# A change to a kernel

A Trainium2 kernel in raw Bass. Each change is traced through the code before it is run; then its result is given, and at the end why.

## The inputs

From the reference program:

~~~python
D_MODEL = 1024
BATCH = 1
SEQ = 512
DEPTH = 2
MIX_WIDTH = D_MODEL // 2
RET_HEADS = 4
RET_V_DIM = MIX_WIDTH // RET_HEADS
RET_QK_DIM = RET_V_DIM // 2
RET_CHUNK = 128
SC_WIDTH = MIX_WIDTH
SC_KERNEL = 3
CF_WIDTH = MIX_WIDTH
CF_KERNEL = 31
N_BRANCH = 3
D_FF = int(round(8 * D_MODEL / 3 / 256)) * 256
FFN_KERNEL = 3
ROPE_BASE = 10000.0
EPS = 1e-6
IN_SIZES = [RET_HEADS * RET_QK_DIM, RET_HEADS * RET_QK_DIM, MIX_WIDTH, MIX_WIDTH,
            SC_WIDTH, SC_WIDTH, SC_WIDTH, CF_WIDTH, CF_WIDTH, N_BRANCH * D_MODEL]
IN_WIDTH = sum(IN_SIZES)
CHUNK = 64
GM_WIDTH = 1024
GM_GROUPS = 4
GM_BLOCK = 128
MLA_HEADS = 8
MLA_NOPE = 128
MLA_ROPE = 64
MLA_VDIM = 128
MLA_QK_DIM = MLA_NOPE + MLA_ROPE
MLA_Q_RANK = 384
MLA_KV_RANK = 256
MLA_WIDTH = MLA_HEADS * MLA_VDIM
ROPE_THETA = 10000.0
Q_BLOCK = 128
LRU_WIDTH = 1280
LRU_BLOCKS = 16
LRU_BW = LRU_WIDTH // LRU_BLOCKS
LRU_C = 8.0
CONV_W = 4
N_IN = sum(IN_SIZES_2)
_drawn_inputs = setup_inputs
def setup_inputs(seed=0):
    out = dict(first_inputs(seed))
    for name, value in second_inputs(seed + 1).items():
        if name != "x":
            out[name + "_2"] = value
    return out
def setup_inputs(seed=0):
    import zlib
    import numpy as np
    out = dict(_drawn_inputs(seed))
    spreads = {}
    factors = {'cf_ln_b': 6.903,
     'pre_norm_g_2': 3.065,
     'gm_ln_g_2': 8.0,
     'gm_ln_b_2': 8.0,
     'gm_bs_2': 7.64,
     'mla_q_norm_g_2': 8.0,
     'mla_kv_norm_g_2': 8.0,
     'lru_conv_b_2': 22.772,
     'lru_b_a_2': 64.0,
     'lru_b_x_2': 64.0,
     'post_norm_g_2': 4.797}
    for name, (base, spread) in spreads.items():
        noise = np.random.default_rng([zlib.crc32(name.encode()), seed]).standard_normal(out[name].shape)
        drawn = base * np.exp(spread * noise) if base else spread * noise
        out[name] = __import__('jax').numpy.asarray(drawn.astype(out[name].dtype))
    for name, factor in factors.items():
        out[name] = (out[name] * factor).astype(out[name].dtype)
    return out
~~~

## The kernel

This version passes the check below. Parts that the changes do not touch are left out, as marked.

~~~python
from contextlib import ExitStack
import concourse.bass as bass
import numpy as np
from concourse import mybir
F32 = mybir.dt.float32
F32R = mybir.dt.float32r
ALU = mybir.AluOpType
ACT = mybir.ActivationFunctionType
AX_X = mybir.AxisListType.X
P = 128
S = 512
NT = S // P
EPS = 1e-6
# ... lines 14 to 68 left out
        A, L = "w_in_2", l + 2
# ... lines 70 to 128 left out
    at, out = 0, {}
# ... lines 130 to 158 left out
ZB_AT = (17, 26, 19, 28, 29, 30, 31, 67)
# ... lines 160 to 167 left out
    def up(self, *events):
        self.n += self.step
        for e in events:
            Signal.value[e] = (self.sem, self.n)
        return self.sem, self.step
def at(*event):
    return Signal.value.get(event, (None, 0))
# ... lines 175 to 178 left out
    def wait_ge(self, sem, value):
        pass
# ... lines 181 to 183 left out
    def wait_ge(self, sem, value):
        assert sem is not None and value > 0, "a wait for what nothing signals"
        if self.past.get(id(sem), 0) < value:
            self.past[id(sem)] = value
            self.e.wait_ge(sem, value)
class Banks:
    def __init__(self):
        self.turn, self.held, self.tile, self.of = 0, set(), [None] * 8, {}
    def take(self, key, hold=False):
        while self.turn in self.held:
            self.turn = (self.turn + 1) % 8
        b = self.turn
        self.turn = (b + 1) % 8
        if hold:
            self.held.add(b)
        before, self.tile[b], self.of[key] = self.tile[b], key, b
        return b, before
    def let_go(self, key):
        self.held.discard(self.of[key])
    def take_from(self, key, old, hold=False):
# ... lines 204 to 206 left out
        before, self.tile[b], self.of[key] = self.tile[b], key, b
# ... lines 208 to 234 left out
    for L in (0, 1):
# ... lines 236 to 241 left out
    for L in (2, 3):
# ... lines 243 to 270 left out
def build(nc, x_in, wst, vec, cst, tab, gmb, gains_in, out):
    ctx = ExitStack()
    with ctx:
# ... lines 274 to 289 left out
        ps = ctx.enter_context(nc.psum_tensor("ps", [P, 8, S], F32))
# ... lines 291 to 298 left out
        def F(i, n=1):
            return view("f", F32, i * S, n * S)
        def R(i):
            return view("h", F32R, 0, 16 * S)[:, i * S:(i + 1) * S] if i < 16 else view("r", F32R, i * S, S)
# ... lines 303 to 319 left out
        def stat(t):
            return small(4 + t)
# ... lines 322 to 333 left out
        def vec1(L, name, n=0):
            return vt[:, L % 2, V1[name] + n:]
        def vec2(L, name, n=0):
# ... lines 337 to 339 left out
        group_done = Signal(sem("s_group_done"))
        hi_cut, lo_cut = (Signal(sem(n)) for n in ("s_hi_cut", "s_lo_cut"))
        act_tile, act_hi, act_square = (Signal(sem(n)) for n in ("s_act_tile", "s_act_hi", "s_act_square"))
        dve_tile, dve_lo, dve_tap, dve_col = (Signal(sem(n)) for n in ("s_dve_tile", "s_dve_lo", "s_dve_tap",
# ... lines 344 to 362 left out
        def tensor(e, w):
            def take(key, hold=False):
                b, before = banks.take(key, hold)
                if before is not None:
                    w.wait_ge(*at("free", before))
                return ps[:, b, :]
# ... lines 369 to 372 left out
            def mm(o, a, b, start, stop):
                return e.matmul(o, a, b, start=start, stop=stop, skip_group_check=True)
# ... lines 375 to 396 left out
            def spread_sum(key, i, wait):
# ... lines 398 to 402 left out
                mm(o, ones_r[:, :], R(lo), False, True).then_inc(*group_done.up(("done", key)))
            def small_step(what, L=None, i=None, j=None):
                if what == "ret_turn":
# ... lines 406 to 410 left out
                    last.then_inc(*group_done.up(("done", ("rt", L, i))))
# ... lines 412 to 428 left out
            def early_second(B):
                for a in range(2):
                    for name in EARLY[B]:
# ... lines 432 to 436 left out
                        if a:
                            banks.let_go(name)
                            last.then_inc(*group_done.up(("done", name), ("closed", NAME[name])))
                banks.turn = banks.of["tr", B, 2, 0]
            def turn_rows(B, t):
                H = ROWS_T[B][2 if t < 3 else 1]
                for a in range(2):
# ... lines 444 to 449 left out
                    last.then_inc(*group_done.up(("done", key)))
            def rows_by(B, t, n, ks, xs, h, l, cols, last_k, closes=None):
# ... lines 452 to 457 left out
                if ends:
                    last.then_inc(*group_done.up(*ends))
# ... lines 460 to 513 left out
            def gate_proj(L, b, g, p, ys, ready, first=0, kind="one"):
# ... lines 515 to 519 left out
                for j in range(8):
# ... lines 521 to 525 left out
                    if kind == "pair":
# ... lines 527 to 535 left out
                        last.then_inc(*group_done.up(("done", key), *closes))
                    else:
                        ks = 8 if len(ys) == 8 else 5
                        o = None
                        for k0 in range(0, len(ys), ks):
# ... lines 541 to 548 left out
                            last.then_inc(*group_done.up(("closed", NAME[name]), *ends))
            def mixer1(L):
# ... lines 551 to 558 left out
                for c in range(4):
                    slot(f"{L}/v{c}")
                    h, l = weights(f"{L}/v{c}")
                    for t in range(NT):
# ... lines 563 to 567 left out
                        if c == 3:
                            closes = (("closed", NAME[f"{L}/v3"]),) if t == NT - 1 else ()
                            last.then_inc(*group_done.up(("done", ("v", L, t)), *closes))
                        elif t == NT - 1:
                            last.then_inc(*group_done.up(("closed", NAME[f"{L}/v{c}"])))
                def retained(h):
# ... lines 574 to 581 left out
                    last.then_inc(*group_done.up(("done", ("o", L, h))))
                    if h:
                        small_step("ret_turn", L, h - 1)
                for h in range(4):
# ... lines 586 to 590 left out
                    for i in range(NT):
                        o, key = take(("qk", L, h, i)), R(K_AT[h])[:, i * P:(i + 1) * P]
                        mm(o[:, 0:S - P * i], key, R(QH_AT[h])[:, i * P:S], True, False)
                        mm(o[:, 0:S - P * i], key, R(QL_AT[h])[:, i * P:S], False, True).then_inc(
# ... lines 595 to 611 left out
            def mixer2(L):
# ... lines 613 to 618 left out
                for p in range(2):
                    slot(f"{L}/qr{p}")
                    h, l = weights(f"{L}/qr{p}")
                    for j in range(2):
# ... lines 623 to 627 left out
                        last.then_inc(*group_done.up(("done", ("qr", L, 2 * p + j)), *closes))
                for n in range(2):
                    h, l = weights(f"{L}/vb{n}")
                    for t in range(NT):
# ... lines 632 to 638 left out
                        last.then_inc(*group_done.up(("done", ("vb", L, n, t)), *closes))
                def heads(h):
                    hi, lo = weights(f"{L}/qk{h}")
                    o = take(("qn", L, h))
                    group(o, hi, lo, [k * P for k in range(3)], qs).then_inc(*group_done.up(("done", ("qn", L, h))))
# ... lines 644 to 650 left out
                def scores(h):
# ... lines 652 to 656 left out
                    for i in range(NT):
                        n = (i + 1) * P
                        b = slice(i * P, n)
                        o = take(("s", L, h, i))
                        three(o[:, 0:n], R(55)[:, b], R(56)[:, b], R(57)[:, 0:n], R(58)[:, 0:n], True, False)
                        mm(o[:, 0:n], qr[:, b], kr_h[:, 0:n], False, False)
                        mm(o[:, 0:n], qr[:, b], kr_l[:, 0:n], False, True).then_inc(
                            *group_done.up(("done", ("s", L, h, i))))
                def turn(h):
                    for a, ms in enumerate(((0,), (1,), (2, 3))):
                        o = take(("pt", L, h, a))
                        c = 0
                        for m in ms:
                            for i in range(m, NT):
# ... lines 671 to 673 left out
                        last.then_inc(*group_done.up(("done", ("pt", L, h, a))))
                def values(h):
                    o = take(("ob", L, h))
                    for a in range(3):
                        w.wait_ge(*at("turned", L, h, a))
                    for t in range(NT):
                        w.wait_ge(*at("vb", L, h // 4, t))
                        last = mm(o[:, t * P:S], F(47 + 4 * (h // 4) + t)[:, (h % 4) * P:(h % 4 + 1) * P],
                                  prob(h % 2)[:, TRI[t]:TRI[t] + S - t * P], t == 0, t == NT - 1)
                    last.then_inc(*group_done.up(("done", ("ob", L, h))))
                def last_gate(some):
                    name = f"{L}/zb7"
                    h, l = weights(name)
                    if some[0] == 0:
                        take(name)
                    last = group(bank(name), h, l, [k * P for k in some], [xs[k] for k in some], some[0] == 0, some[-1] == 7)
                    if some[-1] == 7:
                        last.then_inc(*group_done.up(("done", name), ("closed", NAME[name])))
                heads(0)
                scores(0)
                for h in range(8):
                    if h < 7:
                        heads(h + 1)
                    else:
                        last_gate(range(0, 6))
                    turn(h)
                    if h < 7:
                        scores(h + 1)
                    else:
                        last_gate(range(6, 8))
                    values(h)
                for n in range(2):
                    o = [take(("va", L, n, t)) for t in range(NT)]
                    for c in range(4):
                        name = f"{L}/va{n}_{c}"
                        h, l = weights(name)
                        for t in range(NT):
                            ts = slice(t * P, (t + 1) * P)
                            for i in range(2):
                                k = 2 * c + i
                                last = three(o[t], R(k)[:, ts], R(8 + k)[:, ts], h[:, i * S:(i + 1) * S],
                                             l[:, i * S:(i + 1) * S], k == 0, k == 7)
                            closes = (("closed", NAME[name]),) if t == NT - 1 else ()
                            if c == 3:
                                last.then_inc(*group_done.up(("done", ("va", L, n, t)), *closes))
                            elif closes:
                                last.then_inc(*group_done.up(*closes))
                gate_proj(L, "b", "b", "b", pair(16, 24, 8), ("b_lo", L), first=3)
                for nm in ("u", "za"):
                    tile(f"{L}/{nm}0", xs)
                for j in range(8):
# ... lines 725 to 737 stand in the diff
                        tile(f"{L}/xc{j}", xs)
                    tile(f"{L}/zc{5 * hf}", xs)
                    for j in range(5 * hf, 5 * hf + 5):
                        t = j % 5
                        h, l = weights(f"{L}/lru{j}")
                        w.wait_ge(*at("xc_lo", L, j))
                        for c, key in ((0, "ra"), (2 * P, "ri")):
                            own, far = slice(c, c + P), slice(c + P, c + 2 * P)
                            o = take((key, L, j))
                            three(o, h[:, own], l[:, own], R(21 + t), R(26 + t), True, False)
                            w.wait_ge(*at("far", L, j))
                            if stacked(j):
                                last = mm(o, l[:, far], R(37 + t), False, True)
# ... lines 751 to 753 left out
                            last.then_inc(*group_done.up(("done", (key, L, j)), *closes))
# ... lines 755 to 766 left out
        def scalar(e, w):
            cut_at = [0]
            def cut(upto):
                while cut_at[0] <= min(upto, len(CHUNKS) - 1):
# ... lines 771 to 775 left out
                    elif RING[c] >= NSP:
# ... lines 777 to 783 left out
            def small_step(what, L=None, i=None, j=None):
                if what == "tap" and i == 30:
                    w.wait_ge(*at("glu", L, j))
                    w.wait_ge(*at("landed", f"vec{L}"))
                    e.activation(F(20 + j), F(16 + j), ACT.Identity, bias=vec1(L, "cfb", j)[:, 0:1],
                                 scale=vec1(L, "cfw", 31 * j + 30)[:, 0:1]).then_inc(*act_tile.up(("tap", L, 30, j)))
                elif what == "ret_norm":
                    rs = small(2 + i % 2)
                    w.wait_ge(*at("r_shift", L, i))
                    for n in range(NT):
                        ts = slice(n * P, (n + 1) * P)
                        e.activation(F(40 + i)[:, ts], bank(("o", L, i))[:, ts], ACT.Identity, bias=rs[:, 4 + n:5 + n],
                                     scale=rs[:, n:n + 1]).then_inc(*act_tile.up(("r_norm", L, i, n), ("free", ("o", L, i))))
# ... lines 797 to 805 left out
                elif what in ("ln_split", "ln_split2"):
                    second = what[8:]
                    acc, hi, _ = SUM_AT["ln"]
                    hi_part(F(acc), R(hi), at("ln_added", L, 3) if second else at("ln_sum", L), ("ln_hi" + second, L))
                elif what in ("ln_root", "n_root"):
                    key, i = (("lrow", L), "ln") if what == "ln_root" else (("nrow", L, i), i)
                    w.wait_ge(*at("done", key))
                    w.wait_ge(*at("eps"))
                    e.activation(F(SUM_AT[i][0]), bank(key), ACT.Sqrt, bias=eps).then_inc(
                        *act_tile.up(("deviation", key), ("free", key)))
                elif what == "n_split":
                    acc, hi, _ = SUM_AT[i]
                    hi_part(F(acc), R(hi), at("n_added", L, i), ("ns_hi", L, i))
                elif what == "ln_out":
# ... lines 820 to 823 left out
                    e.activation(q, F(20 + i), ACT.Sigmoid, bias=vec1(L, "lnb", i)[:, 0:1]).then_inc(
                        *act_tile.up(("ln_gate", L, i)))
                    hi_part(q, R(24 + i), at("ln_silu", L, i), ("cf_hi", L, i))
                elif what == "n_squares":
# ... lines 828 to 836 left out
                elif what == "n_apply":
# ... lines 838 to 840 left out
                    for k in range(n):
                        hi_part(F(tmp[k]), R(hi + k), at("n_scaled", L, i, k), ("n_hi", L, i, k))
            last_squares = []
            def squares(B, t, kind):
                for n in range(2):
                    key = ("y", B, t, n)
                    if kind == "y":
                        w.wait_ge(*at("done", key))
                    else:
                        w.wait_ge(*(at("x_new", B, t, n) if B else at("landed", f"x{t}")))
                    m = n + (0 if kind == "y" else 4)
                    if last_squares:
                        w.wait_ge(*at(*last_squares[0]))
# ... lines 854 to 859 stand in the diff
                    e.copy(parts(0, t, a), turned(("tr", B, t, a))).then_inc(*act_hi.up(("h_hi", B, t, a)))
            def hi_part(f, r, wait, event, *more):
                for x in (wait, *more):
                    w.wait_ge(*x)
                e.copy(r, f).then_inc(*act_hi.up(event))
            def copied(key, dst, event, *more):
# ... lines 866 to 868 left out
                e.copy(dst, bank(key)).then_inc(*act_tile.up(event, ("free", key)))
            def boundary(B):
                L = LAYER[B]
                e0 = NAME[EARLY[B][0]] if B < 6 else len(CHUNKS)
                if B in FFN:
                    for k in range(NF):
                        slot(f"{L}/dn0_{k}")
                    for k in range(NF):
                        cut(min(NAME[f"{L}/dn1_{k}"] + LA, e0 - 1))
                        if k == ROWS_AT["y"]:
                            squares(B, 0, "y")
                            squares(B, 1, "y")
                        for t in range(2):
                            if k == ROWS_AT[f"new{t}"] + 1:
                                squares(B, t, "x")
                            if k == ROWS_AT[f"lo{t}"]:
                                h_hi(B, t)
                    squares(B, 2, "y")
                    cut(e0 + 2)
                    squares(B, 3, "y")
                    squares(B, 2, "x")
                    cut(e0 + 3)
                    squares(B, 3, "x")
# ... lines 892 to 897 left out
                squares(B, 0, "y")
                squares(B, 1, "y")
                if B < 6:
                    squares(B, 0, "x")
                    squares(B, 1, "x")
                squares(B, 2, "y")
                if B == 6:
                    squares(B, 3, "y")
# ... lines 906 to 937 left out
            def mixer1(L):
# ... lines 939 to 963 left out
                for h in range(4):
# ... lines 965 to 973 left out
                    e.activation(F(62 + h % 2), bank(key), ACT.Sigmoid).then_inc(*act_tile.up(("g_gate", L, h)))
# ... lines 975 to 996 left out
            def ffn(L):
                for j in range(22):
# ... lines 999 to 1010 left out
                    e.activation(q, F(60 + 3 * (j % 3)), ACT.Sigmoid).then_inc(*act_tile.up(("f_gate", L, j)))
                    hi_part(q, R(16 + j), at("f_out", L, j), ("f_hi", L, j))
                boundary(2 * L + 2)
            def mixer2(L):
                u = small(0)[:, 0:10]
                w.wait_ge(*at("landed", f"vec{L}"))
                e.activation(u, vec2(L, "lam")[:, 0:10], ACT.Abs).then_inc(*act_tile.up(("lam_abs", L)))
                w.wait_ge(*at("lam_abs", L))
                e.activation(u, u, ACT.Exp, scale=-1.0).then_inc(*act_tile.up(("lam_exp", L)))
# ... lines 1020 to 1026 left out
                def gate_head(h):
# ... lines 1028 to 1031 left out
                    e.activation(F(ZB_AT[h]), bank(key), ACT.Tanh, scale=0.5).then_inc(*act_tile.up(("z_tanh", L, h)))
# ... lines 1033 to 1049 left out
                for n in range(2):
                    slot(f"{L}/vb{n}")
                    for t in range(NT):
                        copied(("vb", L, n, t), F(47 + 4 * n + t), ("vb", L, n, t))
                    rope_hi((4, 0)[n])
                def heads(h):
                    slot(f"{L}/qk{h}")
                    more = (at("done", ("s", L, h - 1, 3)),) if h else ()
                    hi_part(bank(("qn", L, h)), R(55), at("done", ("qn", L, h)), ("qn_hi", L, h), *more)
                    hi_part(bank(("kn", L, h)), R(57), at("done", ("kn", L, h)), ("kn_hi", L, h), at("rope_lo", L, 4, 0))
# ... lines 1060 to 1066 left out
                    if h == 5:
                        key = f"{L}/gateb_0"
                        w.wait_ge(*at("done", key))
                        e.activation(gate_at(L, "b", 0), bank(key), ACT.Sigmoid).then_inc(
                            *act_tile.up(("gate", L, "b", 0), ("free", key)))
                def scores(h):
                    mx, rs = small(2 * (h % 2)), small(2 * (h % 2) + 1)
                    w.wait_ge(*at("s_bias", L, h))
                    if h:
                        w.wait_ge(*at("done", ("pt", L, h - 1, 2)))
                    for i in range(NT):
                        n = (i + 1) * P
                        key = ("s", L, h, i)
                        e.activation(PB[:, OFFS[i]:OFFS[i] + n], bank(key)[:, 0:n], ACT.Exp, bias=mx[:, 4 + i:5 + i],
                                     scale=MLA_SCALE, accum_out=rs[:, i:i + 1]).then_inc(
                            *act_tile.up(("exp", L, h, i), ("free", key)))
                def turn(h):
                    for a, c in ((1, 384), (2, 384)):
                        key = ("pt", L, h, a)
                        w.wait_ge(*at("done", key))
                        if h > 1:
                            w.wait_ge(*at("done", ("ob", L, h - 2)))
                        e.copy(prob(h % 2)[:, TRI[a]:TRI[a] + c], bank(key)[:, 0:c]).then_inc(
                            *act_tile.up(("turned", L, h, a), ("free", key)))
                heads(0)
                scores(0)
                for h in range(8):
                    if h < 7:
                        heads(h + 1)
                    else:
                        slot(f"{L}/zb7")
                    turn(h)
                    if h < 7:
                        scores(h + 1)
                    else:
                        gate_head(7)
                    hi_part(F(ZB_AT[h]), R(16 + h), at("b_out", L, h), ("b_hi", L, h))
                for n in range(2):
                    for c in range(4):
                        slot(f"{L}/va{n}_{c}")
                    for t in range(NT):
                        copied(("va", L, n, t), F(32 + 2 * t, 2)[:, n * S:(n + 1) * S], ("va", L, n, t))
                gate_proj(L, "b", "b", "b", first=3)
                for nm in ("u", "za"):
                    slot(f"{L}/{nm}0")
                for j in range(8):
# ... lines 1113 to 1120 left out
                    e.activation(q2, bank(key), ACT.Sigmoid).then_inc(*act_tile.up(("za_gate", L, j)))
                    hi_part(q, R(16 + j), at("a_prod", L, j), ("a_hi", L, j), at("done", ("pr", L, "b", 7)))
                gate_proj(L, "a", "a", "a")
                cc = sm2[:, L % 2, :]
                def c_part(j):
                    hi_part(lru_tmp(j)[1], R(32 + j), at("c_out", L, j), ("c_hi", L, j))
                for hf in range(2):
                    for t in range(5):
# ... lines 1129 to 1136 left out
                        e.activation(F(16 + t), bank(key), ACT.Identity, bias=vec2(L, "cb", j)[:, 0:1],
                                     scale=vec2(L, "cw", 4 * j + 3)[:, 0:1]).then_inc(*act_tile.up(("xc_tap", L, j, 0)))
# ... lines 1139 to 1142 left out
                        hi_part(F(16 + t), R(21 + t), at("xc_tap", L, j, 3), ("xc_hi", L, j), *more)
                    def gates(t):
# ... lines 1145 to 1155 left out
                        e.activation(r, bank(("ra", L, j)), ACT.Tanh, scale=0.5, bias=cc[:, 20 + j:21 + j]).then_inc(
                            *act_tile.up(("ra_tanh", L, j), ("free", ("ra", L, j))))
                        w.wait_ge(*at("done", ("ri", L, j)))
                        e.activation(q, bank(("ri", L, j)), ACT.Tanh, scale=0.5, bias=cc[:, 30 + j:31 + j]).then_inc(
                            *act_tile.up(("ri_tanh", L, j), ("free", ("ri", L, j))))
                        w.wait_ge(*at("ra_tanh", L, j))
                        e.activation(a_, r, ACT.Exp, scale=cc[:, j:j + 1], bias=cc[:, j:j + 1]).then_inc(
                            *act_tile.up(("a", L, j)))
                        w.wait_ge(*at("a", L, j))
                        e.activation(r, r, ACT.Exp, scale=cc[:, 10 + j:11 + j], bias=cc[:, 10 + j:11 + j]).then_inc(
# ... lines 1166 to 1168 left out
                        e.activation(z, bank(f"{L}/zc{j}"), ACT.Tanh, scale=0.5).then_inc(*act_tile.up(("zc_tanh", L, j)))
                    def root(t):
# ... lines 1171 to 1173 left out
                        e.activation(r, r, ACT.Sqrt, scale=-1.0, bias=1.0).then_inc(*act_tile.up(("mult", L, j)))
# ... lines 1175 to 1203 left out
            e.activation(ones_r[:, :], ident, ACT.Identity, bias=1.0, scale=0.0).then_inc(*act_hi.up(("ones_r",)))
# ... lines 1205 to 1209 left out
        def vector(e, w):
# ... lines 1211 to 1230 left out
            def lo_part(f, hi, lo, wait, event):
                w.wait_ge(*wait)
                e.tensor_tensor(lo, f, hi.bitcast(F32), ALU.subtract).then_inc(*dve_lo.up(event))
            def root_all(key, q):
                w.wait_ge(*at("deviation", key))
                e.reciprocal(q, q).then_inc(*dve_col.up(("root",) + key))
            def small_step(what, L=None, i=None, j=None):
                if what == "tap" and i < 30:
# ... lines 1239 to 1241 left out
                    e.scalar_tensor_tensor(out=C, in0=F(16 + j)[:, 0:S - s], scalar=vec1(L, "cfw", 31 * j + i)[:, 0:1],
                                           in1=C, op0=ALU.mult, op1=ALU.add).then_inc(*dve_tap.up(("tap", L, i, j)))
                elif what == "ret_stats":
# ... lines 1245 to 1255 left out
                    e.tensor_scalar(mv[:, 8:12], both[:, 1, :], EPS, None, ALU.add).then_inc(
# ... lines 1257 to 1265 left out
                elif what == "ln_centre":
                    key = ("lnm", L)
                    w.wait_ge(*at("done", key))
                    for j in range(4):
                        e.scalar_tensor_tensor(out=F(20 + j), in0=bank(key), scalar=-1.0 / 512, in1=F(20 + j),
                                               op0=ALU.mult, op1=ALU.add).then_inc(
# ... lines 1272 to 1281 left out
                elif what == "ln_out":
                    C, q = F(20 + i), F(63 + i % 2)
                    w.wait_ge(*at("root", "lrow", L))
                    e.scalar_tensor_tensor(out=C, in0=C, scalar=vec1(L, "lng", i)[:, 0:1], in1=F(SUM_AT["ln"][0]),
                                           op0=ALU.mult, op1=ALU.mult).then_inc(*dve_tile.up(("ln_scaled", L, i)))
                    w.wait_ge(*at("ln_gate", L, i))
                    e.scalar_tensor_tensor(out=q, in0=C, scalar=vec1(L, "lnb", i)[:, 0:1], in1=q, op0=ALU.add,
                                           op1=ALU.mult).then_inc(*dve_tile.up(("ln_silu", L, i)))
                    lo_part(q, R(24 + i), R(28 + i), at("cf_hi", L, i), ("cf_lo", L, i))
                elif what == "n_over":
                    root_all(("nrow", L, i), F(SUM_AT[i][0]))
                elif what == "n_apply":
                    n, src, hi, lo, tmp, gain = (3, 47, 32, 35, (64, 65, 66), "qg") if i == "q" else \
                        (2, 50, 38, 40, (55, 56), "kvg")
                    w.wait_ge(*at("root", "nrow", L, i))
# ... lines 1297 to 1302 left out
                    for k in range(n):
                        lo_part(F(tmp[k]), R(hi + k), R(lo + k), at("n_hi", L, i, k), ("n_lo", L, i, k))
                elif what == "layer_norm":
# ... lines 1306 to 1308 left out
                    e.bn_stats(st[:, 0:6], vv[:, 0:S]).then_inc(*dve_col.up(("bn", L, i, 0)))
                    e.bn_stats(st[:, 6:12], vv[:, S:2 * S]).then_inc(*dve_col.up(("bn", L, i, 1)))
                    w.wait_ge(*at("bn", L, i, 1))
                    e.bn_aggr(mv[:, 0:2], st[:, 0:12]).then_inc(*dve_col.up(("bn", L, i, 2)))
                    w.wait_ge(*at("bn", L, i, 2))
                    e.tensor_scalar(mv[:, 2:3], mv[:, 1:2], EPS, None, ALU.add).then_inc(
                        *dve_col.up(("col", "va", L, i)))
                    w.wait_ge(*at("landed", f"ln{L - 2}0"))
                    e.scalar_tensor_tensor(out=vv, in0=vv, scalar=mv[:, 0:1], in1=F(40, 2), op0=ALU.subtract,
                                           op1=ALU.mult).then_inc(*dve_tile.up(("va_gain", L, i)))
                    w.wait_ge(*at("root", "va", L, i))
                    w.wait_ge(*at("va_gain", L, i))
                    w.wait_ge(*at("landed", f"ln{L - 2}1"))
                    e.scalar_tensor_tensor(out=vv, in0=vv, scalar=mv[:, 3:4], in1=F(42, 2), op0=ALU.mult,
                                           op1=ALU.add).then_inc(*dve_tile.up(("ln", L, i)))
            def mean(B, t, kind):
                m = 0 if kind == "y" else 4
                w.wait_ge(*at("squares", kind, B, t, 1))
                e.tensor_scalar(stat(t)[:, m + 2:m + 3], stat(t)[:, m:m + 1], stat(t)[:, m + 1:m + 2], EPS, ALU.add,
                                ALU.add).then_inc(*dve_col.up(("mean", kind, B, t)))
            def y_mean(B, t):
                T = ROWS_T[B][1]
# ... lines 1331 to 1345 stand in the diff
                    e.scalar_tensor_tensor(out=xt(t, n), in0=F(T[n]), scalar=stat(t)[:, 3:4], in1=xt(t, n), op0=ALU.mult,
                                           op1=ALU.add).then_inc(*dve_tile.up(("x_new", B, t, n)))
            def h_out(B, t):
                H = ROWS_T[B][2 if t < 3 else 1]
                w.wait_ge(*at("root", "x", B, t))
                w.wait_ge(*at("landed", f"gain{B}"))
                for n in range(2):
                    if t in (1, 2):
                        w.wait_ge(*at("done", ("tr", B, t - 1, n)))
                    e.scalar_tensor_tensor(out=F(H[n]), in0=xt(t, n), scalar=stat(t)[:, 7:8], in1=gain(B, 1, n), op0=ALU.mult,
# ... lines 1356 to 1362 left out
            def boundary(B):
                L = LAYER[B]
                e0 = NAME[EARLY[B][0]] if B < 6 else len(CHUNKS)
                if B in FFN:
                    for k in range(NF):
                        slot(f"{L}/dn0_{k}")
                    for k in range(NF):
                        cut(min(NAME[f"{L}/dn1_{k}"] + LA, e0 - 1))
                        for t in range(2):
# ... lines 1372 to 1375 left out
                            if k == ROWS_AT[f"new{t}"] + 1:
                                mean(B, t, "x")
# ... lines 1378 to 1387 left out
                    mean(B, 2, "x")
# ... lines 1389 to 1456 left out
            def mixer1(L):
# ... lines 1458 to 1503 left out
                for j in range(4):
# ... lines 1505 to 1511 left out
                    for s in (1, 2):
                        w.wait_ge(*at("sc_tap", L, j, s - 1))
                        e.scalar_tensor_tensor(out=u[:, s:S], in0=q[:, 0:S - s],
                                               scalar=vec1(L, "scw", 3 * j + 2 - s)[:, 0:1], in1=u[:, s:S],
                                               op0=ALU.mult, op1=ALU.add).then_inc(*dve_tap.up(("sc_tap", L, j, s)))
# ... lines 1517 to 1528 left out
            def ffn(L):
                for j in range(22):
                    for m, nm in enumerate(("upg", "upv")):
# ... lines 1532 to 1534 left out
                        for s in (1, 2):
                            w.wait_ge(*at("f_tap", L, j, m, s - 1))
                            e.scalar_tensor_tensor(out=q[:, s:S], in0=bank(key)[:, 0:S - s],
                                                   scalar=vec1(L, "fcw", 3 * (22 * m + j) + 2 - s)[:, 0:1],
                                                   in1=q[:, s:S], op0=ALU.mult, op1=ALU.add).then_inc(
# ... lines 1540 to 1547 left out
            def mixer2(L):
# ... lines 1549 to 1558 left out
                e.tensor_scalar(d, u, 2.0, None, ALU.add).then_inc(*after())
                inc = after()
                e.reciprocal(d, d).then_inc(*inc)
# ... lines 1562 to 1567 left out
                for odd in (15, 13, 11, 9, 7, 5, 3):
                    inc = after()
                    e.scalar_tensor_tensor(out=pp, in0=pp, scalar=1.0 / odd, in1=z2, op0=ALU.add, op1=ALU.mult).then_inc(*inc)
                inc = after()
                e.scalar_tensor_tensor(out=pp, in0=pp, scalar=1.0, in1=z, op0=ALU.add, op1=ALU.mult).then_inc(*inc)
# ... lines 1573 to 1575 left out
                e.scalar_tensor_tensor(out=d, in0=pp, scalar=2.0, in1=d, op0=ALU.mult, op1=ALU.add).then_inc(*inc)
# ... lines 1577 to 1580 left out
                e.tensor_scalar(cc[:, 20:40], vec2(L, "ba")[:, 0:20], 0.5, None, ALU.mult).then_inc(*dve_col.up(("cc", L)))
                for nm in ("ckv0", "ckv1", "kr"):
                    slot(f"{L}/{nm}")
                def gate_head(h):
                    key, z = f"{L}/zb{h}", F(ZB_AT[h])
                    w.wait_ge(*at("z_tanh", L, h))
                    e.scalar_tensor_tensor(out=z, in0=z, scalar=1.0, in1=bank(key), op0=ALU.add, op1=ALU.mult).then_inc(
# ... lines 1588 to 1623 left out
                def scores(h):
                    mx, rs = small(2 * (h % 2)), small(2 * (h % 2) + 1)
                    for i in range(NT):
# ... lines 1627 to 1637 left out
                    e.reciprocal(rs[:, 4:8], rs[:, 0:4]).then_inc(*dve_tile.up(("s_recip", L, h)))
                    w.wait_ge(*at("s_recip", L, h))
                    for i in range(NT):
# ... lines 1641 to 1647 left out
                        w.wait_ge(*at("done", ("ob", L, h - 2)))
                    e.tensor_copy(prob(h % 2)[:, TRI[0]:TRI[0] + S], bank(key)).then_inc(
                        *dve_tile.up(("turned", L, h, 0), ("free", key)))
                def values(h):
                    key, z = ("ob", L, h), F(ZB_AT[h])
                    w.wait_ge(*at("done", key))
                    w.wait_ge(*at("z_silu", L, h))
                    e.scalar_tensor_tensor(out=z, in0=z, scalar=0.5, in1=bank(key), op0=ALU.mult, op1=ALU.mult).then_inc(
                        *dve_tile.up(("b_out", L, h), ("free", key)))
                    lo_part(z, R(16 + h), R(24 + h), at("b_hi", L, h), ("b_lo", L, h))
                heads(0)
                scores(0)
                for h in range(8):
                    if h < 7:
                        heads(h + 1)
                    else:
                        slot(f"{L}/zb7")
                    turn(h)
                    if h < 7:
                        scores(h + 1)
                    else:
                        gate_head(7)
                    values(h)
                w.wait_ge(*at("landed", f"ws{L - 2}0"))
                e.memset(F(44)[64:128, :].rearrange("p (g i) -> p g i", g=4)[:, :, 0:64], 0.0).then_inc(
                    *dve_tile.up(("masked", L)))
                for n_ in range(2):
                    for c in range(4):
                        slot(f"{L}/va{n_}_{c}")
                gate_proj(L, "b", "b", "b", first=3)
                for nm in ("u", "za"):
                    slot(f"{L}/{nm}0")
                for j in range(8):
# ... lines 1681 to 1683 left out
                    key, q, q2, g = ("mix", L, j), F(49 + j % 3), F(52 + j % 2), j // 2
                    bs = F(45)[:, g * P:(g + 1) * P].unsqueeze(1).to_broadcast([P, NT, P])
# ... lines 1686 to 1689 left out
                    e.tensor_tensor(q[:, :].rearrange("p (b i) -> p b i", b=NT),
                                    bank(key)[:, :].rearrange("p (b i) -> p b i", b=NT), bs, ALU.add).then_inc(
# ... lines 1692 to 1698 left out
                    lo_part(q, R(16 + j), R(24 + j), at("a_hi", L, j), ("a_lo", L, j))
                gate_proj(L, "a", "a", "a")
                def c_part(j):
                    lo_part(lru_tmp(j)[1], R(32 + j), R(42 + j), at("c_hi", L, j), ("c_lo", L, j))
                for hf in range(2):
                    for t in range(5):
# ... lines 1705 to 1709 left out
                        for s in (1, 2, 3):
                            w.wait_ge(*at("xc_tap", L, j, s - 1))
                            e.scalar_tensor_tensor(out=x_[:, s:S], in0=o[:, 0:S - s],
                                                   scalar=vec2(L, "cw", 4 * j + 3 - s)[:, 0:1], in1=x_[:, s:S],
                                                   op0=ALU.mult, op1=ALU.add).then_inc(
# ... lines 1715 to 1731 left out
                    def scan(t):
# ... lines 1733 to 1739 left out
                        e.tensor_tensor_scan(q, a_, r, 0.0, ALU.mult, ALU.add).then_inc(*dve_tile.up(("c_scan", L, j)))
# ... lines 1741 to 1758 left out
            e.memset(half, -0.5).then_inc(*dve_col.up(("half",)))
            e.memset(eps, EPS).then_inc(*dve_col.up(("eps",)))
# ... lines 1761 to 1781 left out
        def gpsimd(e, w):
            def root(src, dst, n, wait, event):
# ... lines 1784 to 1786 left out
            def small_step(what, L=None, i=None, j=None):
                if what == "ret_stats":
# ... lines 1789 to 1792 left out
                    w.wait_ge(*at("root", "ret", L, i))
# ... lines 1794 to 1796 left out
                elif what == "ln_sum":
# ... lines 1798 to 1801 left out
                    e.tensor_tensor(acc, F(20), F(21), ALU.add).then_inc(*pool_sum.up(("ln_sum2", L)))
                    w.wait_ge(*at("ln_sum2", L))
                    e.tensor_tensor(acc, acc, F(22), ALU.add).then_inc(*pool_sum.up(("ln_sum3", L)))
                    w.wait_ge(*at("ln_sum3", L))
                    e.tensor_tensor(acc, acc, F(23), ALU.add).then_inc(*pool_sum.up(("ln_sum", L)))
                elif what == "ln_centre":
                    for j in (1, 2, 3):
# ... lines 1809 to 1811 left out
                        e.tensor_tensor(F(62), F(62), F(62 + j), ALU.add).then_inc(*pool_sum.up(("ln_added", L, j)))
                elif what == "n_squares":
                    acc, tmp = (61, (62, 63)) if i == "q" else (67, (68,))
                    for n, t in enumerate(tmp):
# ... lines 1816 to 1818 left out
                        e.tensor_tensor(F(acc), F(acc), F(t), ALU.add).then_inc(
                            *pool_sum.up(("n_added", L, i) if t == tmp[-1] else ("n_part", L, i)))
                elif what == "layer_norm":
                    mv = small(6 + i % 2)
                    w.wait_ge(*at("col", "va", L, i))
                    e.tensor_tensor(mv[:, 3:4], mv[:, 2:3], half[:, 0:1], ALU.pow).then_inc(
                        *pool_col.up(("root", "va", L, i)))
            def roots(B, *which):
                for kind, t in which:
                    m = 2 if kind == "y" else 6
                    root(stat(t)[:, m:m + 1], stat(t)[:, m + 1:m + 2], 1, at("mean", kind, B, t), ("root", kind, B, t))
            def roped(L, r, cos):
# ... lines 1831 to 1835 left out
                w.wait_ge(*at("sin", L, r))
                e.tensor_tensor(q if L < 2 else t, t, q, ALU.add).then_inc(*pool_tile.up(("roped", L, r)))
            def gains(B):
                w.wait_ge(*at("f_lo", LAYER[B], NF - 1) if B in FFN else at("done", ("pr", LAYER[B], 2 if B < 5 else "c", 7)))
                e.dma_start(F(ROWS_T[B][0], 4), gains_in[B]).then_inc(*landed(f"gain{B}"))
            def boundary(B):
# ... lines 1842 to 1848 stand in the diff
                    roots(B, ("y", 3), ("x", 2))
                else:
                    roots(B, ("x", 2), ("y", 3))
                roots(B, ("x", 3))
            def add_gated(L, b, cut_merged=False):
                M = 48 if L < 2 else 56
                before = {1: 0, 2: 1, "a": "b", "c": "a"}[b]
                for j in range(8):
# ... lines 1857 to 1859 left out
                    e.tensor_tensor(F(M + j), F(M + j), gate_at(L, b, j), ALU.add).then_inc(*pool_sum.up(*events))
# ... lines 1861 to 1917 left out
        def sync(e, w):
# ... lines 1919 to 1968 left out
            w.wait_ge(s_out, 32 * NT)
# ... lines 1970 to 1975 left out
        for program, engine in programs:
            program(engine, Waits(engine))
def pack_weights(a):
# ... lines 1979 to 1986 left out
    for n, (_, pieces) in enumerate(chunks):
        c = 0
        for p in pieces:
            if p[4] == "lru":
                w, l, kind, j, _ = p
# ... lines 1992 to 2030 left out
    after = [None] + [a[n][l] for l in range(2) for n in ("norm_mix_post", "norm_ffn_post")] + list(a["post_norm_g_2"])
    before = [a[n][l] for l in range(2) for n in ("norm_mix_pre", "norm_ffn_pre")] + list(a["pre_norm_g_2"]) + [None]
    for B in range(7):
# ... lines 2034 to 2047 left out
    return np.eye(P, dtype=np.float32), t.reshape(P, 6 * S)
# ... lines 2049 to 2069 left out
~~~

## The check

Each version is built for the chip and then run in the instruction-level simulator with its race detector on. The run must end, and the outputs must be finite and agree with the reference within bounds. A version can fail by a data race, a semaphore race, a deadlock, NaN or inf, wrong values, a read of memory that it has not written, or a refusal by the build. The simulator fills memory that was never written with NaN and refuses most reads of bytes that still belong to an earlier tile.

## Change 1, to the kernel above

~~~diff
--- before.py
+++ after.py
@@ -725,13 +725,14 @@
                     if j < 7:
                         for nm in ("u", "za"):
                             tile(f"{L}/{nm}{j + 1}", xs)
-                    o = take(("mix", L, j))
-                    w.wait_ge(*at("masked", L))
-                    for b in range(NT):
-                        w.wait_ge(*at("ln", L, b))
-                        last = mm(o[:, b * P:(b + 1) * P], F(32 + 2 * b, 2)[:, j * P:(j + 1) * P],
-                                  F(44)[:, (j // 2) * P:(j // 2 + 1) * P], True, True)
-                    last.then_inc(*group_done.up(("done", ("mix", L, j))))
+                    for m in (j, j + 1) if j % 2 == 0 else ():
+                        o = take(("mix", L, m))
+                        w.wait_ge(*at("masked", L))
+                        for b in range(NT):
+                            w.wait_ge(*at("ln", L, b))
+                            last = mm(o[:, b * P:(b + 1) * P], F(32 + 2 * b, 2)[:, m * P:(m + 1) * P],
+                                      F(44)[:, (m // 2) * P:(m // 2 + 1) * P], True, True)
+                        last.then_inc(*group_done.up(("done", ("mix", L, m))))
                 gate_proj(L, "a", "a", "a", pair(16, 24, 8), ("a_lo", L))
                 for hf in range(2):
                     for j in range(5 * hf, 5 * hf + 5):
@@ -854,6 +855,13 @@
                     last_squares[:] = [("squares", kind, B, t, n)]
                     e.activation(F(ROWS_T[B][3]), bank(key) if kind == "y" else xt(t, n), ACT.Square, scale=1.0 / 32,
                                  accum_out=stat(t)[:, m:m + 1]).then_inc(*act_square.up(("squares", kind, B, t, n)))
+                    if (B, t, n) == (6, 3, 0):
+                        w.wait_ge(*at("first_half"))
+                        e.activation(stat(t)[:, 9:10], stat(t)[:, 8:9], ACT.Sqrt).then_inc(*act_tile.up(("root_ready",)))
+                    elif (B, t, n) == (6, 3, 1):
+                        w.wait_ge(*at("squares", kind, B, t, n))
+                        e.activation(stat(t)[:, 2:3], stat(t)[:, 1:2], ACT.Sqrt, bias=stat(t)[:, 8:9]).then_inc(
+                            *act_tile.up(("deviation", "y")))
             def h_hi(B, t):
                 for a in range(2):
                     w.wait_ge(*at("done", ("tr", B, t, a)))
@@ -1331,15 +1339,25 @@
                 w.wait_ge(*at("landed", f"gain{B}"))
                 for n in range(2):
                     key = ("y", B, t, n)
-                    w.wait_ge(*at("squares", "y", B, t, n))
-                    if n:
-                        mean(B, t, "y")
+                    if (B, t) == (6, 3):
+                        w.wait_ge(*at("done", key))
+                    else:
+                        w.wait_ge(*at("squares", "y", B, t, n))
+                        if n:
+                            mean(B, t, "y")
                     if t:
                         w.wait_ge(*at("x_new", B, t - 1, n))
                     e.tensor_tensor(F(T[n]), gain(B, 0, n), bank(key), ALU.mult).then_inc(
                         *dve_tile.up(("y_gained", B, t, n), ("free", key)))
+                    if (B, t, n) == (6, 3, 0):
+                        w.wait_ge(*at("squares", "y", B, t, 0))
+                        e.tensor_scalar(stat(t)[:, 8:9], stat(t)[:, 0:1], EPS, None, ALU.add).then_inc(
+                            *dve_col.up(("first_half",)))
             def renew(B, t):
                 T = ROWS_T[B][1]
+                if (B, t) == (6, 3):
+                    w.wait_ge(*at("deviation", "y"))
+                    e.reciprocal(stat(t)[:, 3:4], stat(t)[:, 2:3]).then_inc(*dve_col.up(("root", "y", B, t)))
                 w.wait_ge(*at("root", "y", B, t))
                 for n in range(2):
                     w.wait_ge(*at("y_gained", B, t, n))
@@ -1842,7 +1860,7 @@
                 gains(B)
                 roots(B, ("y", 0), ("y", 1))
                 if B == 6:
-                    roots(B, ("y", 2), ("y", 3))
+                    roots(B, ("y", 2))
                     return
                 roots(B, ("x", 0), ("x", 1), ("y", 2))
                 if B in FFN:
~~~

### Trace

1. Hunks in order.
 a. `tensor`, mixer2: mix groups m = j and j+1 are issued at even j and none at odd j. This touches the order of `take`, F(32..39), F(44) and `group_done`.
 b. `scalar`, `squares`: after (6,3,0), a wait on `first_half` and a Sqrt of stat(3) column 8 into column 9. After (6,3,1), a Sqrt of column 1 with bias column 8 into column 2.
 c. `vector`, `y_mean`: for (6,3) the waits on squares and the call to `mean` go, and a wait on `done` comes. After n = 0, column 8 = column 0 + EPS.
 d. `vector`, `renew`: for (6,3), the reciprocal of column 2 goes into column 3, signalled as ("root","y",6,3).
 e. `gpsimd`: the root of ("y",3) at B = 6 is dropped.

2. Hunk a, banks. New take order, numbered from 0: u0 za0 u1 za1 m0 m1 u2 za2, then u3 za3 m2 m3 u4 za4 u5 za5, then m4 m5 u6 za6 u7 za7 m6 m7. The total is 24, as before, and the last four agree with the old order, so `banks.turn` leaves the loop unchanged. With no bank held, each take reuses the bank of the take eight earlier. Does any take wait for a consumer whose input is issued later?
 - u3 waits for u0. Consumer 0 needs u0, za0 and m0, issued at 0, 1 and 4.
 - m2 (10) waits for u1 and m3 (11) for za1. Consumer 1 needs m1, issued at 5.
 - u4 (12) waits for m0, za4 (13) for m1.
 - u5 (14) waits for u2. Consumer 2 needs m2 at 10.
 - m4 (16) waits for u3 and m5 (17) for za3. Consumer 3 needs m3 at 11.
 - m6 (22) waits for u5 and m7 (23) for za5. Consumer 5 needs m5 at 17.
 No cycle over banks. The weights order u, za of j+1 is the same, and mix uses no weight chunk.

3. Hunk a, data and signals. m7 runs in the j = 6 trip with F(32+2b,2)[:, 896:1024] and F(44)[:, 384:512], both inside their tiles. `w.wait_ge(*at("masked", L))` and `at("ln", L, b)` stand in front of every group. All eight `("done", ("mix", L, m))` events are still made, in ascending m on the one tensor queue, and `Signal.value` stores whatever count belongs to each. Each block has start and stop both true, so a cleared has_written bit loses no sum. The new bank owner is waited on by `w.wait_ge(*at("free", before))`. This hunk closes.

4. Hunks b and c, names. `up(("first_half",))` stores the key ("first_half",), and `at("first_half")` asks for the same tuple. `("deviation","y")` matches likewise. The old `mean(6,3,"y")` event was read by the pool `roots` entry for ("y",3), and that entry is removed with it. ("root","y",6,3) is now made in `renew` before `w.wait_ge(*at("root", "y", B, t))`. No name is left without a producer.

5. Could B = 6 meet the new scalar branch twice? `squares` with kind "x" stands under `if B < 6` in the printed part, and `if B == 6:` leads to `squares(B, 3, "y")`. The continuation is left out. The FFN boundaries are called as `boundary(2 * L + 2)` for L = 0 and 1, so they are 2 and 4, not 6.

6. Values. Each square sum carries (1/32)^2 = 1/1024. Column 8 = first half + EPS. Sqrt(column 1 + column 8) is the root of the mean square plus EPS, and its reciprocal is what `renew` uses as `stat(t)[:, 3:4]`. The formula holds. Column 8 is written by the vector engine and awaited through `first_half`. Column 1 comes from the accumulator output and is awaited by `at("squares", kind, B, t, n)`. Column 2 is awaited through `deviation`, column 3 through `root`. Width of the small tile: `small(i)` is left out, while other uses of such columns reach `mv[:, 8:12]`, whose origin is not printed. The bias as a [P,1] operand is legal on ScalarE.

7. Deadlock over `first_half`? Scalar stops after squares (6,3,0). Vector makes `first_half` after x_new(6,2,0), which needs root (6,2), which needs squares (6,2,1). That one is earlier on the scalar queue. Vector needs squares(6,3,0), already issued, and nothing later from scalar. The second scalar Sqrt waits only for its own square. `renew(6,3)` then waits for it after both `y_gained` instructions have been issued. No cycle.

8. PSUM access by two engines. Before the change, vector read `bank(key)` only after `w.wait_ge(*at("squares", "y", B, t, n))`, so the ScalarE read of that bank had completed. For (6,3) only `w.wait_ge(*at("done", key))` remains, which is the same event scalar waits on. Is another edge present?
 - n = 0: vector waits for x_new(6,2,0), a chain from squares(6,2,1). Scalar issues squares(6,3,0) once squares(6,2,1) has ended. The two are siblings, so nothing orders the reads of ("y",6,3,0). The longer vector chain makes overlap less likely.
 - n = 1: vector issues `first_half`, then waits for `done` and x_new(6,2,1) and reads bank ("y",6,3,1) with `e.tensor_tensor(F(T[n]), gain(B, 0, n), bank(key), ALU.mult)`. Scalar waits for `first_half`, runs a one-column Sqrt, waits for squares(6,3,0), already met, and reads the same bank in `e.activation(..., ACT.Square, ...)`. Both start from the same event, each read is 512 columns on 128 partitions, and no wait runs from one to the other.

9. Does a pair of reads matter? The Trainium skill's PSUM page says that two engines on one bank and quadrant at once raise PSUM_COLLISION, ScalarE read with VectorE read included, and that colliding readers mostly return wrong data. The rule is to guard by bank × quadrant. Both reads cover all four quadrants. Bytes are only read, so an ordinary byte-overlap test would see nothing; a bank-conflict test would see it.

10. Remaining accesses. F(T[n]) is still protected from the previous row by `w.wait_ge(*at("x_new", B, t - 1, n))`. The missing squares wait also made `("free", key)` cover both readers; B = 6 is the final boundary, so no later take is seen to use it. Pool's roots for y0, y1 and y2 are unchanged.

11. Weighing. The mix reordering, the names, the values and the absence of a cycle all close. The one fault is the unordered ScalarE and VectorE reads of bank ("y",6,3,1), which overlap on the natural schedule, with the same hole at n = 0. The forecast is a PSUM bank conflict; what remains for a pass is that the check may count only pairs with a write.

Verdict before the run: it fails with a data race (chance of passing: 42 in 100).

### Result

The version failed with a data race.

~~~text
PsumBankConflict: PSUM bank conflict (core 0): DVE READ(ps) and the earlier Activation READ(ps) both use PSUM bank 4, partitions 0-31, and nothing orders them: the earlier instruction is Activation instruction #1685 and engine DVE is only synchronized with Activation instructions through #1684.
Prior Instruction I-20714 : ACT Activation wait:S[s_act_square]>=112 out=[dt.float32@f32768_512_156_set:[[512, 128], [1, 512]], dt.float32@sm_set+112:[[160, 128], [1, 1]]] in=[dt.float32@ps_set+2048:[[4096, 128], [1, 512]], 0, 0.03125, 0] func=ActivationFunctionType.Square  update:S[s_act_square]++1
Current Instruction I-25743 : DVE TensorTensor wait:S[s_dve_tile]>=861 out=[dt.float32@f18432_512_143_set:[[512, 128], [1, 512]]] in=[dt.float32@f16384_2048_170_set:[[2048, 128], [1, 512]], dt.float32@ps_set+2048:[[4096, 128], [1, 512]]] op=AluOpType.mult  update:S[s_dve_tile]++1
~~~

## Trying a fix

Step 8 found this. Activation #1685 is the Square of ("y", 6, 3, 0): `sm_set+112` is its accumulator column, `ps_set+2048` bank 4. DVE waits only for S[s_dve_tile]>=861, its own row-2 update. The multiply needs each half's `squares` wait; this also closes n = 1.

~~~diff
--- before.py
+++ after.py
@@ -1340,10 +1340,7 @@
                 for n in range(2):
                     key = ("y", B, t, n)
-                    if (B, t) == (6, 3):
-                        w.wait_ge(*at("done", key))
-                    else:
-                        w.wait_ge(*at("squares", "y", B, t, n))
-                        if n:
-                            mean(B, t, "y")
+                    w.wait_ge(*at("squares", "y", B, t, n))
+                    if n and (B, t) != (6, 3):
+                        mean(B, t, "y")
                     if t:
                         w.wait_ge(*at("x_new", B, t - 1, n))
~~~

Both multiplies of row 3 now follow the Square that reads the same bank. There is no cycle: square 0 precedes multiply 0 and `first_half`, which precede square 1 and multiply 1. The split sum, the ScalarE roots and the reciprocal stay. No tile or bank is added. The remaining risk is a later fault in the small columns or in the left-out end of the boundary, which looks slight. Chance of passing: 91 in 100.

The patched version passed the check.

The pass confirms that the wait on `squares` before each row-3 multiply closes both reads, and that the check finds no fault hidden behind it. The patch cures the fault. It gives up the multiply's start at `done` beside the Square, and keeps the split sum, the ScalarE roots and the mix reordering, none of which was tested alone. The sentence that DVE waits only for 861 was too strong: the message shows one wait on the multiply, and the code also puts the wait on `done` in front of it, which does not order it after the Square. That 861 is the row-2 update rests on left-out lines. The patched version was not run on a chip.

## Why change 1 failed

The deciding rule, in both the message and the Trainium skill's PSUM page, is that two engines reading one bank and quadrant need an order. Before the change, `w.wait_ge(*at("squares", "y", B, t, n))` stood in front of every multiply in `y_mean` and gave that order.

On a chip, reads that overlap in time raise PSUM_COLLISION and mostly return wrong data, by that page. Whether they overlap was not run; n = 1 starts both reads close together.

The trace in hindsight. The forecast was right. Step 8 decided it, by finding that neither the wait on `done` nor the one on `x_new` orders the vector read against the Square, and step 9 supplied the rule that read against read counts.

Step 11 put bank ("y",6,3,1) first and added "with the same hole at n = 0": the reported pair is n = 0, met first, and n = 1 had the same hole later. The checker asks whether an order exists, so the longer chain in step 8 gave n = 0 no protection there.

The result settles the doubt that only pairs with a write might count. The width of `small`, left out in step 6, likely is 16 columns, since the accumulator offset 112 is 7 times 16 for `small(7)`. Steps 5 and 10 leaned on left-out lines about boundary 6. The patched version passed with the split sum and both added Sqrt steps in place, which agrees with steps 6 and 7 on the values and on the absence of a cycle.

To carry over. When a change drops a wait on another engine's PSUM read, or replaces it by a wait on the producing matmul, check that some other wait still orders the two readers wherever they share a bank and quadrant, even though neither writes.
